# A change to a kernel

A Trainium2 kernel in Tile. Each change is traced through the code before it is run; then its result is given, and at the end why.

## The inputs

From the reference program:

~~~python
D_MODEL = 2048
BATCH = 1
SEQ = 256
DEPTH = 2
N_MIXERS = 2
CONV_WIDTH = 31
SSM_GROUP = 16
SSM_GROUPS = D_MODEL // SSM_GROUP
SSM_STATE = 64
D_FF = 4 * D_MODEL
N_CONV_LAYERS = (DEPTH + 1) // 2
N_SSM_LAYERS = DEPTH // 2
EPS = 1e-6
DT_MIN = 1e-3
DT_MAX = 1e-1
kernel_name = "interleaved_conformer_conv_s5_hybrid"
_drawn_inputs = setup_inputs
def setup_inputs(seed: int = 0) -> dict:
    key = jax.random.key(seed)
    ks = jax.random.split(key, 24)
    f32 = jnp.float32
    D, NC, NS, G, P, C = D_MODEL, N_CONV_LAYERS, N_SSM_LAYERS, SSM_GROUPS, SSM_STATE, SSM_GROUP
    def nrm(k, shape, scale):
        return jax.random.normal(k, shape, f32) * scale
    x = jax.random.normal(ks[0], (BATCH, SEQ, D), f32)
    mix_norm = 1.0 + nrm(ks[1], (DEPTH, D), 0.02)
    conv_w_in = nrm(ks[2], (NC, D, 2 * D), D ** -0.5)
    conv_b_in = nrm(ks[3], (NC, 2 * D), 0.02)
    conv_dw = nrm(ks[4], (NC, CONV_WIDTH, D), CONV_WIDTH ** -0.5)
    conv_dw_b = nrm(ks[5], (NC, D), 0.02)
    conv_ln_g = 1.0 + nrm(ks[6], (NC, D), 0.02)
    conv_ln_b = nrm(ks[7], (NC, D), 0.02)
    conv_w_out = nrm(ks[8], (NC, D, D), D ** -0.5)
    conv_b_out = nrm(ks[9], (NC, D), 0.02)
    ssm_lambda_re = -0.5 + nrm(ks[10], (NS, G, P), 0.01)
    ssm_lambda_im = (math.pi * jnp.arange(P, dtype=f32))[None, None, :] + nrm(ks[11], (NS, G, P), 0.01)
    ssm_log_dt = jax.random.uniform(ks[12], (NS, G), f32, math.log(DT_MIN), math.log(DT_MAX))
    ssm_b_re = nrm(ks[13], (NS, G, P, C), (2 * C) ** -0.5)
    ssm_b_im = nrm(ks[14], (NS, G, P, C), (2 * C) ** -0.5)
    ssm_c_re = nrm(ks[15], (NS, G, C, P), P ** -0.5)
    ssm_c_im = nrm(ks[16], (NS, G, C, P), P ** -0.5)
    ssm_d = 1.0 + nrm(ks[17], (NS, D), 0.1)
    ssm_w_glu = nrm(ks[18], (NS, D, 2 * D), D ** -0.5)
    mlp_norm = 1.0 + nrm(ks[19], (DEPTH, D), 0.02)
    mlp_w_up = nrm(ks[20], (DEPTH, D, D_FF), D ** -0.5)
    mlp_w_down = nrm(ks[21], (DEPTH, D_FF, D), D_FF ** -0.5)
    final_norm = 1.0 + nrm(ks[22], (D,), 0.02)
    return {"x": x, "mix_norm": mix_norm,
            "conv_w_in": conv_w_in, "conv_b_in": conv_b_in, "conv_dw": conv_dw,
            "conv_dw_b": conv_dw_b, "conv_ln_g": conv_ln_g, "conv_ln_b": conv_ln_b,
            "conv_w_out": conv_w_out, "conv_b_out": conv_b_out,
            "ssm_lambda_re": ssm_lambda_re, "ssm_lambda_im": ssm_lambda_im,
            "ssm_log_dt": ssm_log_dt, "ssm_b_re": ssm_b_re, "ssm_b_im": ssm_b_im,
            "ssm_c_re": ssm_c_re, "ssm_c_im": ssm_c_im, "ssm_d": ssm_d,
            "ssm_w_glu": ssm_w_glu, "mlp_norm": mlp_norm, "mlp_w_up": mlp_w_up,
            "mlp_w_down": mlp_w_down, "final_norm": final_norm}
def setup_inputs(seed=0):
    import zlib
    import numpy as np
    out = dict(_drawn_inputs(seed))
    spreads = {}
    factors = {'mix_norm': 3.939,
     'conv_b_in': 4.318,
     'conv_ln_g': 3.927,
     'conv_ln_b': 4.791,
     'conv_b_out': 2.819,
     'ssm_lambda_re': 200.0,
     'ssm_log_dt': 24.584,
     'ssm_b_re': 28.112,
     'ssm_b_im': 29.056,
     'ssm_c_re': 27.32,
     'ssm_c_im': 28.224,
     'final_norm': 22.314,
     'conv_dw_b': 5.63,
     'mlp_norm': 4.579,
     'ssm_lambda_im': 8.0,
     'ssm_d': 6.454}
    for name, (base, spread) in spreads.items():
        noise = np.random.default_rng([zlib.crc32(name.encode()), seed]).standard_normal(out[name].shape)
        drawn = base * np.exp(spread * noise) if base else spread * noise
        out[name] = __import__('jax').numpy.asarray(drawn.astype(out[name].dtype))
    for name, factor in factors.items():
        out[name] = (out[name] * factor).astype(out[name].dtype)
    return out
~~~

## The kernel

This version passes the check below. Parts that the changes do not touch are left out, as marked.

~~~python
from contextlib import ExitStack, nullcontext
import math
import concourse.bass as bass
import concourse.tile as tile
from concourse import mybir
from concourse.masks import make_identity
from concourse._compat import with_exitstack
F32 = mybir.dt.float32
F32R = mybir.dt.float32r
AF = mybir.ActivationFunctionType
ALU = mybir.AluOpType
AX = mybir.AxisListType.X
PSUM = bass.MemoryType.PSUM
DRAM = bass.MemoryType.DRAM
P = 128
EPS = 1e-6
D = 2048
T = 256
KB = D // P
NB = T // P
NS = D // 512
TAPS = 31
PAD = TAPS - 1
G, ST, GC = 128, 64, 16
CH = 8
VW = PAD + T + 2
NQ = 4
EARLY = 4
PACKED = (12, 13, 14, 15)
URGENT = 300
class Trunk:
    def __init__(self, ctx, tc, a, out):
        self.tc, self.nc, self.a = tc, tc.nc, a
        self.out = out[0].rearrange("(b p) c -> p b c", p=P)
        self.DF = a["mlp_w_up"].shape[2]
        pool = lambda name, bufs, **k: ctx.enter_context(tc.tile_pool(name=name, bufs=bufs, **k))
        self.const = pool("const", 1)
        self.w = pool("w", 3)
        self.blk = pool("blk", 6)
        self.tmp = pool("tmp", 4)
        self.small = pool("small", 2)
        self.acc = pool("acc", 2, space=PSUM)
        self.ms = pool("ms", 4, space=PSUM)
        self.dram = pool("dram", 1, space=DRAM)
        self.steps = []
        self.pending = []
        self.bg = []
        self.rate = self.credit = 0
        self.raws, self.parts = {}, {}
# ... lines 50 to 55 stand in the diff
        return self.tmp.tile(shape, F32, tag="t4", name=name)
    def t2(self, shape, name="t2"):
        return self.tmp.tile(shape, F32, tag="t2", name=name, bufs=3)
    def bank(self, shape, name="bank"):
        return self.ms.tile(shape, F32, tag="ms", name=name)
    def acc2(self, name="acc"):
        return self.acc.tile([P, 2, 512], F32, tag="acc", name=name)
    def add(self, view, shape, consume, pre=None):
        self.steps.append((view, shape, consume, pre))
    def add_f(self, w2d, k0, c0, consume, pre=None):
        self.add(w2d[k0 * P:(k0 + 8) * P, c0:c0 + 256].rearrange("(k p) n -> p k n", p=P), [P, 8, 256], consume, pre)
    def add_t(self, w2d, k0, c0, consume, pre=None):
        self.add(w2d[k0 * P:(k0 + 4) * P, c0:c0 + 512].rearrange("(k p) n -> p k n", p=P), [P, 4, 512], consume, pre)
    def fetch(self, out, in_):
        with self.behind(self.fetched) if self.fetched is not None else nullcontext():
# ... lines 71 to 76 stand in the diff
        nk = shape[1] // 2
        k = slice(0, shape[1]) if half is None else slice(half * nk, half * nk + nk)
        if len(shape) == 4:
            for j in range(shape[2]):
                self.fetch(raw[:, k, j, :], view[:, k, j, :])
        else:
            self.fetch(raw[:, k], view[:, k])
        self.loaded = i + 1
    def split(self, h, urgent=True):
        i, half = divmod(h, 2)
        raw = self.raws[i] if half == 0 else self.raws.pop(i)
        nk = raw.shape[1] // 2
        sl = raw[:, half * nk:(half + 1) * nk]
        hi = self.w.tile([P, nk] + list(raw.shape[2:]), F32R, tag="hi", name="hi", bufs=4)
        lo = self.w.tile([P, nk] + list(raw.shape[2:]), F32R, tag="lo", name="lo", bufs=4)
        with self.tc.high_priority(offset=URGENT if urgent else 0):
            self.nc.scalar.activation(hi, sl, AF.Copy)
            eng = self.nc.gpsimd if i in self.pool_lo else self.nc.vector
            ins = eng.tensor_tensor(out=lo, in0=sl, in1=hi.bitcast(F32), op=ALU.subtract)
            if i in self.pool_lo:
                self.pool_ins = ins
        self.parts[h] = (hi, lo)
    def after(self, n, fn):
        self.pending.append([n, fn])
    def tick(self):
        for e in self.pending:
            e[0] -= 1
        due = [e for e in self.pending if e[0] <= 0]
        self.pending = [e for e in self.pending if e[0] > 0]
        for e in due:
            e[1]()
    def pop_bg(self, budget):
        self.credit += budget
        while self.credit > 0 and self.bg:
            c, fn = self.bg.pop(0)
            fn()
            self.credit -= c
        if not self.bg:
            self.credit = 0
    def flush(self):
        self.pop_bg(1e9)
        self.credit = 0
    def run_steps(self):
        n = 2 * len(self.steps)
        ns = 0
        for h in range(n):
            i, half = divmod(h, 2)
            _, _, consume, pre = self.steps[i]
            entering = i == self.barrier and half == 0
            if entering:
                pre()
                self.barrier = pre = None
            while self.loaded < min(len(self.steps), i + 4):
                self.load(self.loaded)
            if entering:
                with ExitStack() as es:
                    for ins in self.split_after:
                        es.enter_context(self.behind(ins))
                    while ns < h + 4:
                        self.split(ns, False)
                        ns += 1
            while ns < min(n, h + 4, n if self.barrier is None else 2 * self.barrier):
                self.split(ns)
                ns += 1
            if half == 0 and pre is not None:
                pre()
            hi, lo = self.parts.pop(h)
            consume(hi, lo, half)
            self.tick()
            self.pop_bg(self.rate)
        while self.pending:
            self.tick()
    def keep_warm(self, n, after):
        ps = self.bank([P, P], name="warm")
        with self.behind(after):
            for _ in range(n):
                self.nc.tensor.matmul(ps, lhsT=self.ident, rhs=self.ident, start=True, stop=True)
    def mm_f(self, accs, xT, hi, lo, k0, first, last):
        mm = self.nc.tensor.matmul
        for kk in range(4):
# ... lines 157 to 242 left out
    def setup(self):
        nc, a, const = self.nc, self.a, self.const
        m0 = self.small.tile([KB, P], F32, tag="dg", name="m0")
        nc.scalar.dma_start(out=m0, in_=a["mix_norm"][0].rearrange("(k p) -> k p", p=P))
# ... lines 247 to 260 left out
        nc.tensor.transpose(ps, m0, self.ident[0:KB, 0:KB])
# ... lines 262 to 301 left out
    def packed_taps(self):
        nc = self.nc
        n = len(PACKED)
        self.R = self.blk_tile([P, 3, 4, T + 28], name="R")
# ... lines 306 to 314 left out
        def block(dp, i):
            with self.behind(self.pool_ins):
# ... lines 317 to 320 left out
    def behind(self, ins):
        return self.tc.issue_after(getattr(ins, "ins", ins))
# ... lines 323 to 325 left out
    def conv_in(self):
# ... lines 327 to 331 left out
        for c in range(KB):
            for kc in range(2):
# ... lines 334 to 342 left out
                if c >= 2:
                    self.pool_lo.add(len(self.steps))
# ... lines 345 to 355 left out
        with self.tc.high_priority(offset=URGENT):
# ... lines 357 to 364 left out
    def depthwise_packed(self, c):
        nc = self.nc
        i = PACKED.index(c)
        R = self.R[:, i % 3]
        last = c == KB - 1
        if last:
            for r in range(4):
                for g in range(4):
                    o = R[32 * r:32 * r + 32, g, :]
# ... lines 374 to 379 left out
            self.warm = nc.scalar.activation(warm, R[:, 0, 0:1], AF.Silu)
        else:
            vd = self.dram.tile([P, VW], F32, name=f"vd{i}")
            nc.scalar.dma_start(out=vd, in_=self.vb(c))
            def fetch():
                for r in range(4):
                    nc.scalar.dma_start(out=R[32 * r:32 * r + 32],
                                        in_=vd.rearrange("(g c) t -> c g t", g=4)[:, :, r:r + T + 28])
            self.after(1, fetch)
        def products(ps, q0, q1):
            for q in range(q0, q1):
                for g in range(4):
                    nc.tensor.matmul(ps[32 * g:32 * g + 32, :], lhsT=self.wpk[:, i, 8 * g + q, :],
                                     rhs=R[:, g, 4 * q:4 * q + T], start=q == 0, stop=q == 7, skip_group_check=True)
# ... lines 394 to 450 left out
        if not all(i in self.fed for i in g):
# ... lines 452 to 470 left out
    def centre(self, c, n):
# ... lines 472 to 474 left out
        sq = self.t4([P, n, T], name="sq")
# ... lines 476 to 492 left out
    def ln_finish(self):
# ... lines 494 to 499 left out
        with self.tc.high_priority(offset=URGENT):
# ... lines 501 to 504 left out
        with self.behind(ins):
# ... lines 506 to 520 left out
        with self.behind(self.dg):
            centred(2)
            centred(4)
        for k0 in range(0, KB, 2):
            if k0 % 8 == 0:
                self.sT.append(self.blk_tile([P, 8, 2, T], F32R, name="sT"))
            for k, n in ((0, 1), (1, 1)) if k0 == 0 else ((k0, 2),):
                z = self.t2([P, n, T], name="z")
                ins = nc.vector.tensor_tensor(out=z, in0=self.cblks(k, n), in1=r[:, 0:1, :].broadcast_to([P, n, T]),
# ... lines 530 to 535 left out
            if k0 + 6 < KB:
                with self.behind(ins):
                    centred(k0 + 6)
    def conv_out(self):
# ... lines 540 to 552 left out
        for n in range(NS):
            for kc in range(4):
# ... lines 555 to 568 left out
                if n == 0 and kc < 2:
                    self.pool_lo.add(len(self.steps))
# ... lines 571 to 582 left out
    def mlp(self, layer, last_slice, hooks=None):
# ... lines 584 to 605 left out
        def down(s):
            for n in range(NS):
                by_block = layer == 1 and s == nsl - 1 and n == NS - 1
                for kc in range(2):
# ... lines 610 to 619 left out
                    def consume_by_block(hi, lo, half, kc=kc):
# ... lines 621 to 627 left out
                        def part(h, i):
                            with self.behind(self.mm_last):
# ... lines 630 to 644 left out
                    self.add_t(w_dn, s * 8 + kc * 4, n * 512, consume_by_block if by_block else consume,
                               (hooks or {}).get((nsl - 1 - s, n, kc)))
# ... lines 647 to 697 left out
    def ssm_prep(self):
# ... lines 699 to 702 left out
        self.Kd = self.dram.tile([G, GC, 15 * GC], F32, name="Kd")
        self.Vd = self.dram.tile([P, G, P], F32, name="Vd")
        self.Bd = self.dram.tile([G, 2, ST, GC], F32, name="Bd")
# ... lines 706 to 709 left out
        def loads():
            s["b"] = self.blk_tile([P, 4, ST * GC], name="bb")
# ... lines 712 to 717 left out
            s["g"] = self.tmp.tile([P, GC], F32, tag="g1", name="g1", bufs=1)
            nc.scalar.dma_start(out=s["g"], in_=a["mix_norm"][1].rearrange("(g c) -> g c", c=GC))
            z = self.t2([P, 512], name="zero")
            nc.vector.memset(z, 0.0)
            for h in range(4):
                dma(out=self.Kd[:, 4 * h:4 * h + 4, 0:7 * GC],
                    in_=z[:, 0:4 * 7 * GC].rearrange("g (c e) -> g c e", c=4))
            i3 = self.ident.rearrange("p (j t) -> p j t", t=CH)
            dtau = self.small.tile([P, CH], F32, tag="dtau", name="dtau", bufs=1)
            nc.vector.tensor_reduce(out=dtau, in_=i3.rearrange("p j t -> p t j"), axis=AX, op=ALU.add)
            self.rowsel = const.tile([P, CH, GC], F32, name="rowsel")
            nc.vector.tensor_copy(out=self.rowsel, in_=dtau[:, ::-1].unsqueeze(2).broadcast_to([P, CH, GC]))
# ... lines 730 to 733 left out
            nc.scalar.dma_start(out=dg[:, 1, 0:GC], in_=a["ssm_d"][0].rearrange("(g c) -> g c", c=GC))
            self.tt(dg[:, 0, 0:GC], dg[:, 1, 0:GC], s["g"], ALU.mult)
# ... lines 736 to 741 left out
        def anchored():
            with self.behind(self.pool_ins), self.behind(self.warm):
                loads()
        add(2, anchored)
        def base():
# ... lines 747 to 753 left out
            pw = s["pw"] = self.t4([P, 2, CH, ST], name="pw")
# ... lines 755 to 804 left out
            for d in range(1, CH):
# ... lines 806 to 808 left out
        def gains():
            b = s["b"].rearrange("g i (p c) -> g i p c", c=GC)
            gb = s["g"].unsqueeze(1).broadcast_to([P, ST, GC])
            kb = [s["k"][:, i, :].unsqueeze(2).broadcast_to([P, ST, GC]) for i in range(2)]
            t = self.t4([P, ST, GC], name="gt")
# ... lines 814 to 818 left out
        def wstage(d):
            if d == 0:
                s["ws"] = self.blk_tile([P, 2, GC, 2, ST], name="ws")
            ws = s["ws"][:, d % 2]
            b = s["b"].rearrange("g i (p c) -> g i c p", c=GC)
# ... lines 824 to 826 left out
            else:
                pw = [s["pw"][:, i, d - 1, :].unsqueeze(1).broadcast_to([P, GC, ST]) for i in range(2)]
                t = self.t4([P, GC, ST], name="wt")
                self.cmul(ws[:, :, 0, :], ws[:, :, 1, :], (b[:, 0], b[:, 1]), pw, t, self.ptt)
            dma(out=self.Wd[d * GC:(d + 1) * GC].rearrange("c g x -> g c x"), in_=ws.rearrange("g c i p -> g c (i p)"))
        for d in range(CH):
# ... lines 833 to 844 left out
        def turn(B):
            R = self.t4([P, 2, 16, 32], name="R")
            nc.gpsimd.memset(R[:, 0, :, 0], 1.0)
            nc.gpsimd.memset(R[:, 1, :, 0], 0.0)
            nc.gpsimd.tensor_copy(out=R[:, :, :, 1], in_=s["u"][:, :, 16 * B:16 * B + 16])
            t = self.t2([P, 16, 16], name="rt")
            for k in (1, 2, 4, 8, 16):
                n = min(k, 31 - k)
                lo = [R[:, i, :, 1:n + 1] for i in range(2)]
                by = [R[:, i, :, k:k + 1].broadcast_to([P, 16, n]) for i in range(2)]
                self.cmul(R[:, 0, :, k + 1:k + n + 1], R[:, 1, :, k + 1:k + n + 1], lo, by, t[:, :, 0:n], self.ptt)
            dma(out=self.Rd[:, B], in_=R.rearrange("p i g j -> p (i g j)"))
        for B in range(NQ):
            add(14, lambda B=B: turn(B))
        def powers():
            pw = s["pw"]
            pr, pi = s["pr"], s["pi"] = [self.t4([P, G, CH], name="pv") for _ in range(2)]
# ... lines 862 to 867 left out
            for d in range(1, CH):
# ... lines 869 to 871 left out
        def cload():
# ... lines 873 to 878 left out
            s["c12"] = self.blk_tile([P, 2, G, GC], name="c12")
# ... lines 880 to 890 left out
        def bload():
            s["bv"] = self.blk_tile([P, 2, 2048], name="bv")
            s["b"] = s["bv"][:, 0, :]
            for h in range(0, G, 32):
                dma(out=s["b"][:, h * GC:(h + 32) * GC].rearrange("p (g c) -> p g c", c=GC),
                    in_=self.Bd[h:h + 32].rearrange("g i p c -> (i p) g c"))
        add(6, bload)
        def vstage(k):
            vs = s["bv"][:, 1, 0:1152].rearrange("p (g d c) -> p g d c", d=9, c=GC)
            g = slice(8 * k, 8 * k + 8)
            c = [s["c12"][:, i, g, :].unsqueeze(2).broadcast_to([P, 8, 8, GC]) for i in range(2)]
            p = [s[x][:, g, :].unsqueeze(3).broadcast_to([P, 8, 8, GC]) for x in ("pr", "pi")]
            t = self.t4([P, 8, 8, GC], name="vt")
# ... lines 904 to 909 left out
        def kstage(k):
            vs = s["bv"][:, 1, 0:1152].rearrange("p (g x) -> p g x", x=9 * GC)
            bs = s["bv"].rearrange("p i x -> p (i x)")
            ps = self.bank([P, 2, P], name="kp")
            for gl in range(8):
                q, hh = gl % 4, gl // 4
                nc.tensor.matmul(ps[32 * q:32 * q + 32, hh, :], lhsT=bs[:, (8 * k + gl) * GC:(8 * k + gl + 2) * GC],
# ... lines 917 to 919 left out
            for j in range(2):
                self.stt(ks[:, j, 0:GC], self.m32[:, 0:GC], self.dgl[:, k, j:j + 1], ks[:, j, 0:GC], ALU.mult, ALU.add)
            kd = self.Kd.rearrange("(k h q) c e -> k q c h e", k=16, h=2, q=4)
            for q in range(NQ):
                dma(out=kd[k, q, :, :, 7 * GC:15 * GC], in_=ks[32 * q:32 * q + GC])
# ... lines 925 to 929 left out
    def ssm_slice(self, n):
        nc = self.nc
        if n == 0:
            self.ssq = self.new_ssq()
            self.chunks = []
            self.xJ = self.blk_tile([P, NQ, CH, P], name="xJ")
        self.sumsq(self.ssq, n, n == NS - 1)
        s = slice(n * 512, (n + 1) * 512)
        xsv = self.xs.rearrange("(b p) c -> p b c", p=P)
        nc.scalar.dma_start(out=xsv[:, :, s], in_=self.x[:, :, s])
        rows = self.xs.rearrange("(j t) c -> j t c", t=CH)
        for q in range(NQ):
            c0 = n * 512 + q * P
            self.xj = nc.gpsimd.dma_start(out=self.xJ[32 * q:32 * q + 32, n], in_=rows[:, :, c0:c0 + P])
        def chunks(late=None):
            xr = self.t4([P, 8, CH, GC], name="xr")
            o, x = xr.rearrange("p g t c -> p t g c")[:, ::-1], self.xJ[:, n].rearrange("p t (g c) -> p t g c", c=GC)
            if n < 2:
                nc.gpsimd.tensor_copy(out=o, in_=x)
            else:
                nc.scalar.activation(o, x, AF.Copy)
            if late is not None:
                late.append(lambda: transposes(xr))
            else:
                transposes(xr)
        def transposes(xr):
            for g in range(0, 8, 4):
                ps = self.bank([P, 4, P], name="ut")
                for gg in range(4):
                    nc.tensor.transpose(ps[:, gg, :], xr[:, g + gg].rearrange("p t c -> p (t c)"), self.ident)
                nc.scalar.activation(self.xJ[:, n, g:g + 4, :], ps, AF.Copy)
        self.chunks.append(chunks)
        if n < 2:
            self.after(4, chunks)
    def table(self, kind, B):
        if kind == "R":
            t = self.t4([P, 2, 16, 32], name="R")
            self.fetch(t.rearrange("p i g j -> p (i g j)"), self.Rd[:, B])
        else:
            t = self.blk_tile([P, 32, P], name=kind + "t")
        if kind in "WV":
            src = self.Wd if kind == "W" else self.Vd
            for h in range(0, 32, 16):
                self.fetch(t[:, h:h + 16, :], src[:, 32 * B + h:32 * B + h + 16, :])
        elif kind == "M":
            base = self.Kd[32 * B:32 * B + 32]
            for d in range(CH):
                self.fetch(t[d * GC:(d + 1) * GC], base[:, :, d * GC:d * GC + P].rearrange("g c x -> c g x"))
        self.tables[kind, B] = t
    def ssm_start(self):
        nc = self.nc
        r = self.rstd_tok(self.ssq)
        rs = self.small.tile([P, NB, 16], F32, tag="rs", name="rs", bufs=1)
        for b in range(NB):
            self.ts(rs[:, b], self.selj, r[:, b:b + 1], ALU.mult)
        ps = self.bank([P, 32], name="rj")
        self.keep_warm(18, self.mm_last)
        self.rj = nc.tensor.matmul(ps, lhsT=self.rowsel.rearrange("p t c -> p (t c)"),
                                   rhs=rs.rearrange("p b j -> p (b j)"), start=True, stop=True)
        self.rJ = self.small.tile([P, 32], F32, tag="rJ", name="rJ", bufs=1)
        self.scaled = nc.vector.tensor_copy(out=self.rJ, in_=ps)
        warm = self.small.tile([P, 1], F32, tag="ld", name="ld")
        with self.behind(self.sq):
            self.warm = nc.scalar.activation(warm, self.ones[:, 0:1], AF.Gelu_apprx_tanh)
        self.S = self.blk_tile([P, 4, 2, 16, 32], name="S")
        for i in range(2):
            nc.gpsimd.memset(self.S[:, i, :, :, 0], 0.0)
        self.X = {}
    def ssm_scale(self, B):
        with self.behind(self.scaled):
            for g in range(0, 8, 4):
                u = self.xJ[:, B, g:g + 4, :].rearrange("p g (q j) -> p (g q) j", j=32)
                self.scaled = self.nc.vector.tensor_tensor(out=u, in0=u, in1=self.rJ.unsqueeze(1).broadcast_to([P, 16, 32]),
                                                           op=ALU.mult)
    def ssm_front(self, B):
        nc = self.nc
        U = self.xJ[:, B]
        W = self.tables.pop(("W", B))
        X = self.t4([P, 2, 8, ST], name="X")
        for g in range(8):
            if g % 4 == 0:
                A = self.bank([P, 4, 2, ST], name="xw")
            for q in range(NQ):
                nc.tensor.matmul(A[32 * q:32 * q + 32, g % 4], lhsT=U[:, g, 32 * q:32 * q + 32],
# ... lines 1014 to 1019 stand in the diff
                self.xtr = nc.tensor.transpose(ps[i][:, g].rearrange("p q j -> p (q j)"),
                                    X[:, i, 2 * g:2 * g + 2, :].rearrange("p g x -> p (g x)"), self.ident)
        self.X[B] = ps
    def ssm_scan(self, B):
        nc = self.nc
        ps, R = self.X.pop(B), self.tables.pop(("R", B))
        S, t = self.S[:, B % 2], self.S[:, 2:4]
        m = self.t2([P, 16, 32], name="m")
        with self.behind(self.xj if B else self.pow_ins):
            nc.gpsimd.tensor_copy(out=m, in_=self.m8[:, 16 * B:16 * B + 16].unsqueeze(2).broadcast_to([P, 16, 32]))
            self.m0 = nc.gpsimd.memset(m[:, :, 0], 0.0)
        ps = [p.rearrange("p g q j -> p q g j")[:, :, :, 0:31] for p in ps]
        re = lambda x: x.rearrange("p (q g) j -> p q g j", q=NQ)[:, :, :, 1:32]
        c, s = re(R[:, 0]), re(R[:, 1])
        t1, t2 = re(t[:, 0, 0]), re(t[:, 1, 0])
        self.tt(re(S[:, 0]), c, ps[0], ALU.mult)
        self.tt(t1, s, ps[1], ALU.mult)
        self.tt(re(S[:, 1]), c, ps[1], ALU.mult)
        self.tt(t2, s, ps[0], ALU.mult)
        self.tt(re(S[:, 0]), re(S[:, 0]), t1, ALU.add)
        self.tt(re(S[:, 1]), re(S[:, 1]), t2, ALU.subtract)
        flat = lambda x: x.rearrange("p g j -> p (g j)")
        for i in range(2):
            nc.vector.tensor_tensor_scan(out=flat(S[:, i]), data0=flat(m), data1=flat(S[:, i]), initial=0.0,
                                         op0=ALU.mult, op1=ALU.add)
        b = lambda i: R[:, i].unsqueeze(1).broadcast_to([P, 2, 16, 32])
        self.tt(t[:, 0], b(0), S, ALU.mult)
        self.tt(t[:, 1], b(1), S, ALU.mult)
        SS = self.t4([P, 16, 2, 32], name="SS")
        for h in range(2):
            r = slice(64 * h, 64 * h + 64)
            self.tt(SS[0:64, :, h, :], t[r, 0, 0], t[r, 1, 1], ALU.subtract)
            self.scaled = nc.vector.tensor_tensor(out=SS[64:128, :, h, :], in0=t[r, 0, 1], in1=t[r, 1, 0], op=ALU.add)
        return SS
    def ssm_local(self, B):
        nc = self.nc
        M = self.tables.pop(("M", B))
        if B < 2:
            A = self.acc2()
            A = self.mv[B] = [A[:, h].rearrange("p (g t c) -> p g t c", g=4, c=GC) for h in range(2)]
        else:
            A = self.mv[B] = [self.bank([P, 4, CH, GC], name="mv") for _ in range(2)]
        U = self.xJ[:, B]
        for g in range(8):
            for q in range(NQ):
                self.mmm = nc.tensor.matmul(A[g // 4][32 * q:32 * q + 32, g % 4], lhsT=U[:, g, 32 * q:32 * q + 32],
                                 rhs=M[:, 8 * q + g, :], start=g % 4 == 0, stop=False, skip_group_check=True)
    def ssm_back(self, B):
        nc = self.nc
        SS = self.ssm_scan(B)
        V = self.tables.pop(("V", B))
# ... lines 1071 to 1077 stand in the diff
                                 rhs=V[:, 8 * q + g, :], start=False, stop=g % 4 == 3, skip_group_check=True)
        for g in (0, 4):
            nc.scalar.activation(y[:, :, g:g + 4, :].rearrange("p t g c -> p g t c"), A[g // 4], AF.Gelu_apprx_tanh)
        if B % 2 == 0:
            self.yT.append(self.blk_tile([P, 8, 2, T], F32R, name="yT"))
        Y = [self.bank([P, 4, P], name="yt") for _ in range(2)]
        for t in range(CH):
            self.yt = nc.tensor.transpose(Y[t // 4][:, t % 4], y[:, t].rearrange("p g c -> p (g c)"), self.ident)
        k = (B % 2) * 4
        for hh in range(2):
            src = Y[hh].rearrange("p t (q j) -> p q j t", q=NQ)
            hi, lo = (self.yT[-1][:, k:k + 4, i, :].rearrange("p q (j t) -> p q j t", t=CH)[:, :, :, 4 * hh:4 * hh + 4]
                      for i in range(2))
            self.yhi = self.hsplit(src, hi, lo)
    def glu(self):
        w = self.a["ssm_w_glu"][0]
        st = {}
        self.yT = []
        get = self.table
        def begin():
            self.mv = {}
            self.ssm_start()
            with self.behind(self.warm):
                self.chunks[2]()
            for B in range(3):
# ... lines 1103 to 1143 stand in the diff
                for h in (1, 0):
                    def consume(hi, lo, half, n=n, B=B, h=h):
                        if B == 0 and half == 0:
                            st[h] = self.acc2()
                            if n == 0 and h == 1:
                                st["ssq"] = self.new_ssq()
                        k0 = (B % 2) * 4 + half * 2
                        self.mm_t(st[h], lambda kk: self.yT[B // 2][:, k0 + kk], hi, lo,
                                  B == 0 and half == 0, B == NQ - 1 and half == 1)
                        if B == NQ - 1 and half == 1 and h == 1:
                            st["g"] = self.t4([P, NB, 512], name="sg")
                            self.nc.scalar.activation(st["g"], st[1], AF.Sigmoid)
                        if B == NQ - 1 and half == 1 and h == 0:
                            if n == 0:
                                self.new_hT()
                            self.glu_out(n, st[0], st["g"])
                            self.feed(n, st["ssq"], "mlp1")
                    pre = None
                    if n == 0:
                        self.pool_lo.add(len(self.steps))
                    if n == 0 and h == 1:
                        pre = begin if B == 0 else (lambda B=B: more(B))
                    self.add_t(w, B * 4, h * D + n * 512, consume, pre)
    def glu_out(self, n, val, g):
        s = self.x[:, :, n * 512:(n + 1) * 512]
        self.tt(g, val, g, ALU.mult)
        self.tt(s, s, g, ALU.add)
    def final_slice(self, n):
        nc = self.nc
        if n == 0:
            self.ssq = self.small.tile([P, NB, NS + 1], F32, tag="ssqF", name="ssqF", bufs=1)
            self.gF = self.blk_tile([P, D], name="gF")
            nc.gpsimd.dma_start(out=self.gF, in_=self.a["final_norm"].unsqueeze(0).broadcast_to([P, D]))
        s = slice(n * 512, (n + 1) * 512)
        self.sumsq(self.ssq, n)
        self.tt(self.x[:, :, s], self.x[:, :, s], self.gF[:, s].unsqueeze(1).broadcast_to([P, NB, 512]), ALU.mult)
    def final_add(self, b, i, c, acc):
        xc = self.x[:, b, D - 512 + c.start:D - 512 + c.stop]
        self.tt(xc, xc, acc, ALU.add)
        junk = self.t2([P, c.stop - c.start], name="junk")
        ssq = self.ssq[:, b, NS - 1 + i:NS + i]
        if i == 0:
            self.nc.scalar.activation(junk, xc, AF.Square, accum_out=ssq)
        else:
            self.nc.vector.scalar_tensor_tensor(out=junk, in0=xc, scalar=1.0, in1=xc, op0=ALU.mult, op1=ALU.mult,
                                                accum_out=ssq)
    def final_block(self, b):
        nc = self.nc
        n = NS - 1 + b
        s0 = self.small.tile([P, 1], F32, tag="ssa", name="ssa")
        nc.vector.tensor_reduce(out=s0, in_=self.ssq[:, b, 0:n], axis=AX, op=ALU.add)
        self.ts(s0, s0, 1.0 / D, ALU.mult, EPS, ALU.add)
        ss = self.small.tile([P, 1], F32, tag="ssb", name="ssb")
        ins = self.stt(ss, self.ssq[:, b, n:n + 1], 1.0 / D, s0, ALU.mult, ALU.add)
        r = self.small.tile([P, 1], F32, tag="rb", name="rb")
        nc.gpsimd.tensor_tensor(out=r, in0=ss, in1=self.mhalf[:, 0:1], op=ALU.pow)
        xc = self.x[:, b, D - 512:]
        with self.behind(ins):
            self.tt(xc, xc, self.gF[:, D - 512:], ALU.mult)
        for n in range(NS):
            s = slice(n * 512, (n + 1) * 512)
            xc = self.x[:, b, s]
            if n % 2:
                nc.scalar.activation(xc, xc, AF.Copy, scale=r)
            else:
                self.ts(xc, xc, r, ALU.mult)
            nc.sync.dma_start(out=self.out[:, b, s], in_=xc)
    def store_x(self, n):
        s = slice(n * 512, (n + 1) * 512)
        self.nc.sync.dma_start(out=self.out[:, :, s], in_=self.x[:, :, s])
    def build(self, stop=None):
        store = lambda n, *_: self.store_x(n)
        self.pool_lo = set()
        self.rate = 8
        self.conv_in()
        self.conv_out()
        self.setup()
        self.packed_taps()
        if stop == "conv":
            self.feed = store
# ... lines 1224 to 1230 left out
        def first():
            self.end_prep()
            self.table("W", 0)
        get = lambda *k: lambda: self.table(*k)
        self.mlp(0, self.ssm_slice, {(1, 0, 1): first, (1, 1, 1): get("W", 1), (1, 2, 1): get("M", 0), (0, 0, 0): get("V", 0),
                                     (0, 2, 0): get("R", 0), (0, 3, 0): get("R", 1)})
# ... lines 1237 to 1246 left out
def kernel(**inputs):
# ... lines 1248 to 1252 left out
    for name, value in inputs.items():
        a = np.ascontiguousarray(value)
        arrays[f"in_{name}_dram"] = a
        aps[name] = nc.dram_tensor(f"in_{name}_dram", a.shape, mybir.dt.from_np(a.dtype), kind="ExternalInput").ap()
    out = nc.dram_tensor("out_0_dram", _OUT[0], mybir.dt.from_np(np.dtype(_OUT[1])), kind="ExternalOutput").ap()
# ... lines 1258 to 1261 left out
~~~

## The check

Each version is built for the chip and then run in the instruction-level simulator with its race detector on. The run must end, and the outputs must be finite and agree with the reference within bounds. A version can fail by a data race, a semaphore race, a deadlock, NaN or inf, wrong values, a read of memory that it has not written, or a refusal by the build. The simulator fills memory that was never written with NaN and refuses most reads of bytes that still belong to an earlier tile. Tile gives a tile its slot at its first write; tiles of one tag take their slots in the order in which the code first writes them, while other ready work may be reordered; a deadlock over slots is found when the kernel is built. The race detector takes semaphore waits and drains, with what follows from them, as order. Queue order serves between TensorE's matmuls and transposes, except in the row-tile case below; on another engine it does not order a compute instruction's write after an earlier compute instruction's read, whatever the distance. It also counts as data races, when nothing orders them, two engines on one PSUM bank and 32-partition quadrant, reads included; two matmuls from different row tiles of one tiling mode into one bank and quadrant; and two Pool instructions in which different Q7 cores both read or both write the same 16 partitions, the cores being counted from each operand's start partition. A wait on an engine's compute instruction covers its earlier compute instructions. Most reads of SBUF or PSUM bytes last written under another tensor's name are refused, padding included.

## Change 1, to the kernel above

~~~diff
--- before.py
+++ after.py
@@ -50,6 +50,7 @@
         self.loaded = 0
         self.fetched = None
         self.barrier = None
+        self.before_load = {}
     def blk_tile(self, shape, dt=F32, name="blk"):
         return self.blk.tile(shape, dt, tag="blk", name=name)
     def t4(self, shape, name="t4"):
@@ -71,6 +72,8 @@
             self.fetched = self.nc.sync.dma_start(out=out, in_=in_)
     def load(self, i, half=None):
         view, shape, _, _ = self.steps[i]
+        for kind in self.before_load.pop(i, ()):
+            self.table(*kind)
         if not half:
             self.raws[i] = self.w.tile(shape, F32, tag="raw", name="raw", bufs=3)
         raw = self.raws[i]
@@ -1014,6 +1017,10 @@
                                  rhs=W[:, 8 * q + g, :], start=g % 4 == 0, stop=g % 4 == 3, skip_group_check=True)
             if g % 4 == 3:
                 self.xev = nc.scalar.activation(X[:, :, g - 3:g + 1, :].rearrange("p i g x -> p g i x"), A, AF.Copy)
+        self.X[B] = X
+    def ssm_turn(self, B):
+        nc = self.nc
+        X = self.X[B]
         ps = [self.bank([P, 4, NQ, 32], name="xtr") for _ in range(2)]
         for i in range(2):
             for g in range(4):
@@ -1071,7 +1078,7 @@
         A = self.mv.pop(B)
         y = self.t4([P, CH, 8, GC], name="y")
         if B == 0:
-            self.keep_warm(18, self.mmm)
+            self.keep_warm(9, self.mmm)
         for g in range(8):
             for q in range(NQ):
                 self.vmm = nc.tensor.matmul(A[g // 4][32 * q:32 * q + 32, g % 4], lhsT=SS[:, 4 * q + g // 2, g % 2, :],
@@ -1103,41 +1110,40 @@
                 self.ssm_scale(B)
             self.ssm_front(0)
             get("W", 2)
+            self.ssm_turn(0)
+            self.ssm_front(1)
             get("M", 1)
-            self.ssm_front(1)
+            self.ssm_turn(1)
             with self.behind(self.xtr):
                 self.ssm_local(0)
+            get("R", 2)
+            get("V", 1)
             xev, late = self.xev, []
             with self.behind(xev):
                 self.chunks[3](late)
+            with self.behind(self.mmm):
+                self.ssm_front(2)
+            get("W", 3)
             self.ssm_back(0)
+            self.turned = self.scaled
+            self.split_after = (xev, self.turned, self.m0)
+            with self.behind(self.vmm):
+                self.ssm_turn(2)
             with self.behind(self.vmm), self.behind(self.yhi):
                 late[0]()
-            self.turned = self.scaled
-            self.split_after = (xev, self.turned, self.m0)
-            get("V", 1)
-            with self.behind(self.yt):
-                self.ssm_front(2)
-            get("W", 3)
             with self.behind(self.yt):
                 self.ssm_local(1)
-            get("M", 2)
-            get("R", 2)
             self.ssm_back(1)
-            get("V", 2)
         def more(B):
             if B == 1:
                 self.ssm_scale(3)
                 self.ssm_front(3)
+                self.ssm_turn(3)
             if B < 3:
                 self.ssm_local(B + 1)
-            if B == 1:
-                get("M", 3)
-                get("R", 3)
-            if B < 3:
                 self.ssm_back(B + 1)
-            if B == 1:
-                get("V", 3)
+        self.before_load = {len(self.steps) + i: t for i, t in ((4, (("M", 2), ("V", 2))), (5, (("R", 3),)),
+                                                                (6, (("M", 3), ("V", 3))))}
         self.barrier = len(self.steps)
         for n in range(NS):
             for B in range(NQ):
~~~

### Trace

1. The hunks in order.
   - `__init__` adds the dict `before_load`.
   - `load` pops `before_load[i]` and fetches those tables ahead of the raw tile (tags `blk`, `t4`, `raw`; SP queue).
   - `ssm_front` now ends with `self.X[B] = X`, an SBUF tile of tag `t4`. The new `ssm_turn` does the transposes into two `ms` banks and its last visible line stores `self.X[B] = ps`.
   - `keep_warm(18, ...)` in `ssm_back` becomes 9.
   - `begin` is reordered. `R2` and `V1` are fetched before `chunks[3](late)`, `ssm_front(2)` moves ahead of `ssm_back(0)`, `ssm_turn(2)` follows it, and `M2`/`V2` leave.
   - `more` loses its fetches, gains `ssm_turn(3)`, and `before_load` is filled for steps +4, +5 and +6.

2. Are the late tables there in time? With `b` the barrier step, `load(b+4)` runs at i=b+1, `load(b+5)` at b+2 and `load(b+6)` at b+3. `more(1)` is the `pre` of b+2 and runs after that step's loads. M2 and V2 exist since b+1, and R2 since `begin`. `more(2)` runs at b+4, and R3 (b+2), M3 and V3 (b+3) exist. `more(3)` does nothing. No key is missing, and each `pop` finds its table.

3. Does `blk` (6 slots) fit? On entering `begin`, W0, W1, M0, V0 and xJ are held, and S is the sixth. Later first writes are:
   - W2 on W0's slot after front(0)
   - M1 on W1's after front(1)
   - V1 on M0's after local(0)
   - W3 on W2's after front(2)
   - yT0 on V0's after the V matmuls of back(0)
   - M2 on M1's, V2 on V1's
   - yT1 on W3's
   - M3 and V3 on M2's and V2's

   Each release stands on work that does not need the newcomer, so `blk` closes taken by itself.

4. Does `ms` (4 banks) fit? turn(0) and turn(1) hold two banks each until scan(0) and scan(1) read them. front(2) then wants a bank `A` before back(0) is written. Can it get one? scan(0)'s first four `tt` lines read `ps[0]` and `ps[1]` of block 0 and need no new bank. Since ready work may be reordered, they can go first and free two banks. front(2)'s two `A` tiles then take these. The warm bank follows once an `A` is evacuated, and that evacuation writes X2, so it depends on tag `t4`. The banks alone do not block.

5. Now `t4`, whose pool is `pool("tmp", 4)`. The `t4` line passes no `bufs`, so there are 4 slots. First writes in code order around `begin`:
   - R0 and R1, fetched by the mlp hooks, are held until scan(0) and scan(1).
   - `chunks[2]()` writes xr2 and its transposes run at once, so it frees.
   - front(0) writes X0, freed by turn(0).
   - front(1) writes X1, freed by turn(1).
   - `get("R", 2)` writes R2, held until scan(2).
   - `chunks[3](late)` writes xr3. Its transposes are only appended to `late`.
   - `ssm_front(2)` writes X2 by `nc.scalar.activation(X[...], A, AF.Copy)`.
   - scan(0), in back(0), writes SS0, and back(0) then writes y0.

6. Occupancy with those numbers. After turn(1) the slots are R0, R1 and two free. R2 takes one and xr3 the other, making R0, R1, R2, xr3: four of four. X2 is next in the tag's order. Which slot can it get? R0's: scan(0) reads it last in `self.tt(t[:, 0], b(0), S, ...)` and `self.tt(t[:, 1], b(1), S, ...)`, both before SS is written. X2 therefore enters, and the slots are X2, R1, R2, xr3.

7. Then SS0 wants a slot for `self.tt(SS[0:64, ...])`. Each holder in turn:
   - X2 is released by the transposes of `ssm_turn(2)`. They stand under `with self.behind(self.vmm)`, where `self.vmm` is the last V matmul of back(0), with `lhsT=SS[...]`. It needs SS0.
   - xr3 is released by `late[0]()`, under `behind(self.vmm), behind(self.yhi)`. The same matmul and the split of its output come first. It needs SS0.
   - R1 is released by scan(1), whose last reads of it write `t[:, 0]` and `t[:, 1]`. `t` is `self.S[:, 2:4]`, the same bytes for each B, and SS0's `tt` lines read `t[r, 0, 0]`, `t[r, 1, 1]` and the others. scan(1)'s writes must follow those reads, hence SS0's write.
   - R2 is released by scan(2), in `more(1)`, which uses the same `t` after scan(1). It needs SS0 too.

   All four wait for SS0, and SS0 waits for one of the four.

8. Could another order escape? SS0 before X2 is excluded, because tiles of one tag are first written in code order and `ssm_front(2)` precedes `ssm_back(0)`. Leaving R2 or xr3 out until SS0 has its slot is excluded likewise, since both first writes precede X2's. Could R0 and R1 have been released earlier? `self.tables.pop(("R", B))` occurs only in `ssm_scan`, so they could not. Is some slot freed by a tile of the left-out lines? A slot held by an older tile would only worsen the count, and 4 is all of the tag's slots.

9. Does the count agree with the passing code? There R2 was fetched after local(1), and X2 was written after back(0). With R0 and R1 fetched earlier, the order before SS0 in `begin` was xr2, X0, X1, xr3. Going into scan(0) the holders were R0, R1 and xr3; R0 left before SS0 was written, so SS0 and y0 had two slots. That version fills exactly four. The change puts two more tiles, R2 and X2, ahead of SS0, while only R0 leaves, so the count is one over.

10. The remaining places. `self.split_after` uses `self.scaled` and `self.m0` right after back(0), the values of scan(0), as before; front and turn assign neither. `keep_warm(9, ...)` only shortens a junk matmul run in its own bank. `X = self.X[B]` in turn reads the tile front wrote under the same name, and its operands stay SBUF for PE with PSUM output. `behind(self.mmm)` on front(2) names a matmul of local(0), issued earlier, so that edge closes no cycle.

11. Weighing. Table timing, `blk` and the bank order close. The `t4` cycle does not depend on timing: X2, R1, R2 and xr3 all hold until SS0 is written, and SS0 has no fifth slot. It exists on every schedule that keeps the tag's order, and it is met when the scheduler assigns slots in the build, before any data access could race. The forecast is a deadlock over the `t4` slots.

Verdict before the run: it deadlocks (chance of passing: 4 in 100).

### Result

The version deadlocked.

~~~text
DeadlockException: Deadlock detected!
Tile hi_10300 (needed by I-10302, InstActivation from kernel.py::96) is waiting for a slot of tag 'hi' (without tag= or offset=, a tile's tag is its name) of pool 'w' (bufs=4); all of that tag's slots are held by hi_10270, hi_10274, hi_10278, hi_10282.
Tile SS_10081 (needed by I-10082, InstTensorTensor from kernel.py::667) is waiting for a slot of tag 't4' of pool 'tmp' (bufs=4); all of that tag's slots are held by R_10021, R_9761, X_10028, xr_10026.
If the tiles on a line above must be live at the same time, raise bufs= for their tag or give some of them another tag.
  line 1264, in kernel: with tile.TileContext(nc, schedule_with_timeline_sim=True) as tc:
~~~

## Trying a fix

Steps 6 and 7 found this: `SS_10081` waits on `t4` (`bufs=4`), held by `R_10021` (R2), `R_9761` (R1), `X_10028` and `xr_10026`. One early tile must go. Moving only R2's fetch behind `late[0]()` keeps `ssm_front(2)` early.

~~~diff
--- before.py
+++ after.py
@@ -1117,5 +1117,4 @@
             with self.behind(self.xtr):
                 self.ssm_local(0)
-            get("R", 2)
             get("V", 1)
             xev, late = self.xev, []
@@ -1132,4 +1131,5 @@
             with self.behind(self.vmm), self.behind(self.yhi):
                 late[0]()
+            get("R", 2)
             with self.behind(self.yt):
                 self.ssm_local(1)
~~~

R0, R1, xr3 and X2 now fill four slots. SS0 takes R0's, y0 takes SS0's after the V matmuls, and R2 takes X2's or xr3's before SS1. The SP queue meets R2 after W3, and its wait needs no later fetch. The four `ms` banks stay the tightest new place: Y0 precedes turn(2), and scan(1) frees the banks for the late transposes. Left-out helpers leave some risk, but the count closes. Chance of passing: 77 in 100.

The patched version passed the check.

The run confirms that taking R2 out of the early order closes the `t4` fault, and that slots and banks fit in this version, which was not run on a chip. It cures the fault. It gives up the early R2 fetch: W3 and the late transposes now come first in the code. "R2 takes X2's or xr3's before SS1" is too narrow, because scan(1)'s last reads can also free R1's. The message does not say which slot R2 takes.

## Why change 1 failed

The deciding rule, from the stated check, is that tiles of one tag are first written in code order. An early first write therefore takes its slot ahead of a later one, even when its reader must wait for that later tile. Before the change these lines were protected because R2 and X2 were both written after `ssm_back(0)`, which left SS0 the fourth slot.

The `hi` line is likely a consequence: the consumes that free `hi` need `yT` from `ssm_back(0)`.

On a chip. The build stops while the instructions are being ordered, so no program exists and nothing reaches a chip.

The trace in hindsight. The forecast was right, and steps 5 to 7 decided it. The recount in step 9 stands, and the patched version passes with one tile fewer ahead of SS0.

Step 7 goes beyond what the printed lines show in one place, where it takes from `behind(self.yhi)` that "the split of its output come first". `issue_after` adds edges only on the engine of the named instruction, so `behind(self.yhi)` gives the transposes an edge only if `hsplit`, which is left out, returns a TensorE instruction. The edge behind `self.vmm` suffices for the cycle.

The trace did not foresee the `hi` line. Steps 3 and 4 found room in `blk` and the banks, and the patched version's pass agrees with that. No run showed a second fault.

To carry over. When a tile's first write is moved ahead of another of the same tag, list the holders at each first write in code order and ask whether any can be released before the next one is written. Count edges added by `behind` and scratch shared between stages among the things a release waits for.
